# A change to a kernel

A Trainium2 kernel in raw Bass. Each change is traced through the code before it is run; then its result is given, and at the end why.

## The inputs

From the reference program:

~~~python
D_MODEL = 4096
BATCH = 1
SEQ = 256
DEPTH = 1
HEAD_DIM = 128
Q_BLOCK = 128
SUPER_LEN = 1024
ROPE_THETA = 10000.0
NORM_EPS = 1e-6
SB_HEADS = 4
DSA_HEADS = 4
DSA_KV_HEADS = 1
DSA_IDX_HEADS = 4
DSA_IDX_DIM = 64
DSA_TOPK = 256
NSA_HEADS = 4
NSA_KV_HEADS = 1
NSA_CMP_LEN = 32
NSA_CMP_STRIDE = 16
NSA_SLC_LEN = 32
NSA_N_SEL = 8
NSA_WINDOW = 512
NSA_FORCED_SCORE = 1e4
DIL_PATTERNS = ((128, 1), (512, 4), (2048, 16))
DIL_GROUPS = len(DIL_PATTERNS)
DIL_HEADS_PER_GROUP = 2
DIL_MAX_WINDOW = max(w for w, _ in DIL_PATTERNS)
N_BRANCHES = 4
GATE_RANK = 256
PEER_HEADS = 8
PEER_N_KEYS = 64
PEER_EXPERTS = PEER_N_KEYS ** 2
PEER_KEY_DIM = 128
PEER_TOPK = 16
SB_W = SB_HEADS * HEAD_DIM
DSA_Q_W = DSA_HEADS * HEAD_DIM
DSA_KV_W = DSA_KV_HEADS * HEAD_DIM
DSA_IQ_W = DSA_IDX_HEADS * DSA_IDX_DIM
NSA_Q_W = NSA_HEADS * HEAD_DIM
NSA_KV_W = NSA_KV_HEADS * HEAD_DIM
DIL_Q_W = DIL_GROUPS * DIL_HEADS_PER_GROUP * HEAD_DIM
DIL_KV_W = DIL_HEADS_PER_GROUP * HEAD_DIM
def setup_inputs(seed: int = 0) -> dict:
    key = jax.random.key(seed)
    ks = jax.random.split(key, 16)
    def nrm(k, shape, scale):
        return jax.random.normal(k, shape, jnp.float32) * scale
    return {
        'x': nrm(ks[0], (BATCH, SEQ, D_MODEL), 1.0),
        'norm_mix': 1.0 + nrm(ks[1], (DEPTH, D_MODEL), 0.02),
        'w_in': nrm(ks[2], (DEPTH, D_MODEL, IN_WIDTH), D_MODEL ** -0.5),
        'qk_gain': 1.0 + nrm(ks[3], (DEPTH, N_QK_GAINS, HEAD_DIM), 0.02),
        'nsa_pe': nrm(ks[4], (DEPTH, 2, NSA_CMP_LEN, HEAD_DIM), 0.1),
        'nsa_w1': nrm(ks[5], (DEPTH, 2, NSA_CMP_LEN, HEAD_DIM, HEAD_DIM), (NSA_CMP_LEN * HEAD_DIM) ** -0.5),
        'nsa_w2': nrm(ks[6], (DEPTH, 2, HEAD_DIM, HEAD_DIM), HEAD_DIM ** -0.5),
        'gate_down': nrm(ks[7], (DEPTH, D_MODEL, GATE_RANK), D_MODEL ** -0.5),
        'gate_up': nrm(ks[8], (DEPTH, N_BRANCHES, GATE_RANK, D_MODEL), GATE_RANK ** -0.5),
        'w_branch': nrm(ks[9], (DEPTH, BRANCH_WIDTH, D_MODEL), SB_W ** -0.5),
        'w_out': nrm(ks[10], (DEPTH, D_MODEL, D_MODEL), D_MODEL ** -0.5),
        'norm_ffn': 1.0 + nrm(ks[11], (DEPTH, D_MODEL), 0.02),
        'peer_wq': nrm(ks[12], (DEPTH, D_MODEL, PEER_HEADS * PEER_KEY_DIM), D_MODEL ** -0.5),
        'peer_subkeys': nrm(ks[13], (DEPTH, PEER_HEADS, 2, PEER_N_KEYS, PEER_KEY_DIM // 2), (PEER_KEY_DIM // 2) ** -0.5),
        'peer_u': nrm(ks[14], (DEPTH, PEER_EXPERTS, D_MODEL), D_MODEL ** -0.5),
        'peer_v': nrm(ks[15], (DEPTH, PEER_EXPERTS, D_MODEL), (PEER_HEADS * PEER_TOPK) ** -0.5),
    }
def setup_inputs(seed=0):
    import zlib
    import numpy as np
    out = dict(_drawn_inputs(seed))
    spreads = {}
    factors = {'norm_mix': 3.2, 'qk_gain': 8.0, 'nsa_pe': 3.708, 'norm_ffn': 23.199}
    for name, (base, spread) in spreads.items():
        noise = np.random.default_rng([zlib.crc32(name.encode()), seed]).standard_normal(out[name].shape)
        drawn = base * np.exp(spread * noise) if base else spread * noise
        out[name] = __import__('jax').numpy.asarray(drawn.astype(out[name].dtype))
    for name, factor in factors.items():
        out[name] = (out[name] * factor).astype(out[name].dtype)
    return out
~~~

## The kernel

This version passes the check below. Parts that the changes do not touch are left out, as marked.

~~~python
from dataclasses import dataclass
import numpy as np
import concourse.bass as bass
from concourse import mybir
F32 = mybir.dt.float32
F32R = mybir.dt.float32r
BF16 = mybir.dt.bfloat16
U32 = mybir.dt.uint32
ALU = mybir.AluOpType
ACT = mybir.ActivationFunctionType
AX = mybir.AxisListType.X
P = 128
S = 256
NT = S // P
D = 4096
KT = D // P
HD = 128
# ... lines 18 to 26 left out
A_Q, A_V = 3920, 4944
NCOL = 5456
# ... lines 29 to 43 left out
RING = 4
LEAD = RING - 1
CPG = KT // 2
GRP = D // 512
# ... lines 48 to 55 left out
CH_WQ = CH_OUT + GRP * CPG
CH_U = CH_WQ + 2 * CPG
# ... lines 58 to 75 left out
OUT_PAIRS = (Pair(0, CH_OUT, FAST[4:], 0), Pair(1, CH_OUT + 2 * CPG, FAST, 2))
# ... lines 77 to 96 left out
NCMP = (S - 32) // 16 + 1
PH, PK = 8, 16
KB = 1024
NX2 = 24
HOT = 8
ROUNDS = S // HOT
B_READY, C_READY, D_READY, A_READY = 51, 83, 131, 179
NORM_AT = {"b": 52, "c": 91, "d": 132}
# ... lines 105 to 111 stand in the diff
CMP_PART = (0, 1, 2, 3, 4, 5, 6, 7, 14, 15, 12, 13, 8, 9, 10, 11)
CMP_LOAD = {30: "a", 32: "b", 34: "c", 46: "d"}
CMP_SPLIT = [33 + 2 * k if k < 8 else 72 + 2 * (k - 8) for k in range(16)]
CMP_B = 66
CMP_HID = (69, 70, 83, 91)
CMP_OUT = 95
# ... lines 118 to 124 stand in the diff
CONST_AT = 22
WARM = 13
ROWS_AT, SQUARES_X, FIRST_OUT = (18, 20, 23, 25), (22, 24, 27, 29), 31
SQUARES_H = (CH_WQ + 5, CH_WQ + 8, CH_WQ + 10, CH_WQ + 13)
ROW_WIDTHS = ((0, 1, 16), (1, 2, 8), (3, 4, 4), (7, 8, 2), (15, 1, 1))
NPAIR = sum(n * w for _, n, w in ROW_WIDTHS)
# ... lines 131 to 144 left out
def key_count(br, h, part):
    return NCMP if (br, part) == ("c", 0) else (h + 1) * P
# ... lines 147 to 152 left out
def fast_count(pair, kp):
    return pair.first_t + pair.fast.index(kp)
def first_part(br, part):
# ... lines 156 to 161 stand in the diff
    RG0 = XT0 + 64 * KB
    MG0 = RG0 + 12 * RING * KB
    CN0 = MG0 + 32 * KB
    def at(name, shape, dt, off):
        return nc.alloc_sbuf_tensor_at(name, shape, dt, offset=off)
# ... lines 167 to 177 left out
    xt_raw = at("xt_raw", [P, KT, S], F32, MG0)
    rows = at("rows", [P, NT, D], F32, MG0)
    feat = {"c": at("feat_c", [P, 6, S], F32, MG0), "b": at("feat_b", [P, 7, S], F32, MG0 + 8 * KB),
            "d": at("feat_d", [P, 8, S], F32, MG0 + 8 * KB), "a": at("feat_a", [P, 8, S], F32, XT0),
# ... lines 182 to 187 stand in the diff
    rope_tmp = at("rope_tmp", [P, 8 * HD], F32, MG0 + 28 * KB)
    ident = const("ident", [P, P])
    g_mix = const("g_mix", [P, KT])
# ... lines 191 to 193 left out
    proj = const("proj", [P, NT, NCOL])
    row = NCOL * 4
    def over(name, shape, col):
        first = PJ0 + col * 4 // 512 * 512
        second = PJ0 + (row + col * 4 + (0 if col else 511)) // 512 * 512
# ... lines 199 to 206 left out
    mix_d = [nc.dram_tensor(f"mix_blocks{i}", (4, 32, 4, 256), F32, kind="Internal").ap() for i in range(2)]
    causal = const("causal", [P, NT, S])
    cmp_bp = at("cmp_bp", [P, 2, 32, 3, NCMP], BF16, cursor[0])
    cmp_zero = at("cmp_zero", [P, P], BF16, cursor[0] + 2 * 32 * 3 * NCMP * 2)
    head_blk, head_in, head_d = {}, {}, {}
    for b, to in (("c", [MG0 + 8 * KB]), ("d", [PJ0 + i * row + in_cols(9).start * 4 for i in range(2)]),
                  ("a", [XT0 + 40 * KB])):
        _, _, heads, parts = BLOCKED[b]
        n = heads // parts
        head_blk[b] = [at(f"head_blk_{b}{i}", [P, 4, n, NT, 32], F32, to[i]) for i in range(parts)]
        head_in[b] = [at(f"head_in_{b}{i}", [P, 4, n * NT, 32], F32, to[i]) for i in range(parts)]
        head_d[b] = nc.dram_tensor("head_blocks_" + b, (parts, 4, 32, 4, n * 64), F32, kind="Internal").ap()
# ... lines 219 to 221 left out
    gains = const("gains", [P, 8, HD])
    cmp_mask = const("cmp_mask", [P, NT, NCMP])
    pe_t = const("pe_t", [P, 2, 32])
    cmp_w2 = const("cmp_w2", [P, 2, P])
    cmp_b = const("cmp_b", [P, 2, 32, NCMP])
    cmp_h = const("cmp_h", [P, 2, NCMP])
    def cmp_at(i):
        if i >= 14:
            return PJ0 + (i - 14) * row + in_cols(4).start * 4
        return MG0 + 2 * KB * (i - (8 if 8 <= i < 12 else 1 if i >= 12 else 0))
# ... lines 232 to 298 left out
    out_s_raw = at("out_s_raw", [P, 4, 4, P], F32, MG0 + 24 * KB)
    out_s_hi = [at(f"out_s_hi{g}", [P, 4, 4 - 2 * g, P], F32R, PJ0 + (32 - 16 * g) * KB) for g in range(2)]
    out_s_lo = [at(f"out_s_lo{g}", [P, 4, 4 - 2 * g, P], F32R, PJ0 + (40 - 20 * g) * KB) for g in range(2)]
    out_t_raw = at("out_t_raw", [P, 2, 2, 512], F32, MG0 + 8 * KB)
    out_t_hi = at("out_t_hi", [P, 2, 2, 512], F32R, MG0 + 24 * KB)
    out_t_lo = at("out_t_lo", [P, 2, 2, 512], F32R, PJ0 + 8 * KB)
    out_sums = [at(f"out_sums{i}", [P, 512], F32, MG0 + (8 + 2 * i) * KB) for i in range(2)]
# ... lines 306 to 316 left out
    nsa_gate, top8, k_ms, k_rstd = piece(24), piece(8), piece(1, NCMP), piece(1, NCMP)
    soft_den, soft_inv = piece(16), piece(16)
    acc = nc.alloc_psum_tensor("acc", [P, 2, NT, 512], F32)
    side = nc.alloc_psum_tensor("side", [P, 4, 512], F32)
    def sems(*names):
        return [nc.alloc_semaphore(n) for n in names]
# ... lines 323 to 332 left out
    cmp_p1, cmp_r1, cmp_p2, cmp_split, cmp_summed = sems("cmp_p1", "cmp_r1", "cmp_p2", "cmp_split", "cmp_summed")
# ... lines 334 to 337 left out
    head_ms_done, head_rstd_done, heads_ready = sems("head_ms_done", "head_rstd_done", "heads_ready")
    turned, turned_copied = sems("turned", "turned_copied")
    head_blocked, head_stored, head_moved, head_copied = sems(
        "head_blocked", "head_stored", "head_moved", "head_copied")
    z_turned, z_hi_done, z_lo_done = sems("z_turned", "z_hi_done", "z_lo_done")
# ... lines 343 to 348 stand in the diff
        "cmp_square", "cmp_rstd", "cmp_normed", "cmp_turned", "cmp_ready")
    stick_scores, stick_soft, stick_masked = sems("stick_scores", "stick_soft", "stick_masked")
# ... lines 351 to 369 left out
    dve_chain, act_chain, pool_chain = sems("dve_chain", "act_chain", "pool_chain")
# ... lines 371 to 394 left out
    def head_parts(br):
        return sum(BLOCKED[b][3] for b in list(BLOCKED)[:list(BLOCKED).index(br) + 1])
    def flat(ap):
        return ap.rearrange("p a b -> p (a b)")
# ... lines 399 to 426 left out
    ROW_END = {n: CH_OUT + {0: 2 * CPG, 1: 2 * CPG + 20, 2: 4 * CPG, 3: 4 * CPG + 10}.get(n, (n + 1) * CPG)
# ... lines 428 to 430 left out
    for n in range(GRP):
        for j in range(2):
            at_slot = {NX2 // 4: CH_WQ + LEAD, GRP - 1: CH_WQ + 11}.get(n, ROW_END[n] + LEAD + 9)
# ... lines 434 to 440 left out
    with nc.Block() as block:
        @block.sync
        def _(sp):
# ... lines 444 to 524 left out
        def _(pe):
# ... lines 526 to 617 left out
            def turn_z():
                pe.wait_ge(cmp_ready, 1)
                evacuated(pe, (Z_COL + 2 * P - FIRST - 1) // 512 + 1)
                for h in range(NT):
                    for b in range(2):
                        mm = pe.transpose(side[:, 2, (2 * h + b) * P:(2 * h + b + 1) * P],
                                          proj[:, h, Z_COL + b * P:Z_COL + (b + 1) * P], ident[:])
                mm.then_inc(z_turned, 1)
            def index_scores(h):
# ... lines 627 to 629 left out
                q, nk = feat["i"], (h + 1) * P
                for i in range(4):
                    half = slice(64 * (i % 2), 64 * (i % 2) + 64)
                    mm = pe.matmul(side[:, i % 2, (i // 2) * S:(i // 2) * S + nk],
                                   q[half, i // 2, tile_rows(h)], q[half, 2, 0:nk], start=True, stop=True)
                mm.then_inc(index_ready, 1)
            def cmp_hidden_part(q):
# ... lines 637 to 640 left out
                pe.wait_ge(cmp_split, 4 * q + 4)
                if q % 2 == 0:
                    w = q // 2
                    pe.matmul(cmp_sums(w), cmp_zero[:], cmp_bp[:, w, 0:2].rearrange("p l b n -> p (l b n)")[:, 0:5 * NCMP],
                              start=True, stop=False)
                for k in range(4 * q, 4 * q + 4):
                    w, l0 = CMP_PART[k] // 8, 4 * (CMP_PART[k] % 8)
                    for l in range(4):
                        for p in range(3):
                            o = cmp_sums(w)[:, p * NCMP:(p + 3) * NCMP]
                            mm = pe.matmul(o, cmp_pc[k % 8][:, p, l, :], flat(cmp_bp[:, w, l0 + l]),
                                           start=False, stop=(k % 8 == 7 and l == 3 and p == 2))
                mm.then_inc(cmp_hidden, 1)
            def cmp_second():
                pe.wait_ge(cmp_act, 1)
                for w in range(2):
                    mm = pe.matmul(side[0:NCMP, 2, 128 * (w + 1):128 * (w + 2)], cmp_h[:, w, :], cmp_w2[:, w, :],
                                   start=True, stop=True)
                mm.then_inc(cmp_out, 1)
            def cmp_turn():
                pe.wait_ge(cmp_normed, 1)
                pe.transpose(side[:, 2, 64:64 + NCMP], k_cmp[:], ident[0:NCMP, 0:NCMP]).then_inc(cmp_turned, 1)
# ... lines 663 to 671 stand in the diff
                    pe.wait_ge(head_copied, head_parts(br))
                f = feat[br]
                if br == "b":
# ... lines 675 to 682 left out
                nk = key_count(br, h, part)
                for r, (q, key) in enumerate(pairs):
                    mm = pe.matmul(side[:, r // 2, (r % 2) * S:(r % 2) * S + nk], f[:, q, tile_rows(h)],
                                   key[:, 0:nk], start=True, stop=True)
                mm.then_inc(scores_ready, 1)
            def turn_probs(i):
                br, h, part = PASSES[i]
                nk = key_count(br, h, part)
                probs = probs_of[h]
                pe.wait_ge(probs_ready, i + 1)
                for s in range(2 if nk > P else 1):
                    for r in range(2 if br == "d" else 4):
                        mm = pe.transpose(side[0:min(nk, P), s, r * P:(r + 1) * P],
                                          probs[:, 3 * r if br == "d" else r, s * P:min((s + 1) * P, nk)], ident[:])
# ... lines 697 to 703 stand in the diff
                        pe.wait_ge(out_lo_done, done)
                if (br, part) == ("c", 0):
                    mm = pe.matmul(side[:, 3, :], v_cmp[:], probs_t[0:NCMP, 0, :, :], start=False, stop=True)
                elif br == "d":
                    for hs in range(2):
# ... lines 709 to 719 stand in the diff
                pe.wait_ge(head_copied, head_parts("a"))
# ... lines 721 to 727 stand in the diff
                        mm = pe.matmul(side[:, 2 * u + r, s * S:S + s * P],
                                       feat["a"][:, 4 + 2 * u + r, tile_rows(s)], feat["a"][:, 2 * u + r, s * P:S],
                                       start=True, stop=True)
# ... lines 731 to 743 left out
            def stick_values(u):
                pe.wait_ge(stick_weights, u + 1)
                for r in range(2):
                    for s in range(2):
                        col = A_V + (2 * u + r) * HD
                        mm = pe.matmul(side[:, 2 * u, r * S + s * P:(r + 1) * S], proj[:, s, col:col + HD],
                                       stick_e[u][:, r, s * S:S + s * P], start=(s == 0), stop=(s == 1))
                mm.then_inc(stick_out, 1)
            def turn_queries(n):
                evacuated(pe, GN_WQ + n // 2)
                pe.wait_ge(xt_lo_done, 2 * KT)
                for r in range(2):
                    for h in range(NT):
                        mm = pe.transpose(side[:, n, r * S + h * P:r * S + (h + 1) * P],
                                          peer_q[:, h, (2 * n + r) * HD:(2 * n + r + 1) * HD], ident[:])
# ... lines 759 to 777 left out
            def scatter(n):
# ... lines 779 to 782 left out
                for t in range(HOT):
                    b, c = divmod(t, HOT // 2)
                    mm = pe.matmul(side[:, 2 * (n % 2) + b, c * 96:(c + 1) * 96], hot_c[n % 3][:, t, :],
                                   flat(hot_q[:, n % 3, t]), start=True, stop=True)
                mm.then_inc(scattered, 1)
            def between(s):
                for n, t in enumerate(TURNS):
# ... lines 790 to 799 left out
                if s == CMP_OUT + 6:
                    cmp_turn()
# ... lines 802 to 810 stand in the diff
                if s in STICK_SUM:
                    stick_cumulate(STICK_SUM.index(s))
# ... lines 813 to 988 left out
        def _(act):
# ... lines 990 to 992 left out
            def hi(chunk, slot, width, m4):
# ... lines 994 to 996 left out
                nc.scalar.activation(w_hi[:, slot, 0:width], w_raw[:, slot, 0:width], ACT.Copy).then_inc(hi_ready, 1)
# ... lines 998 to 1009 left out
            def evacuate_in(g):
                act.wait_ge(chunk_used, g * CPG + CPG)
                act.wait_ge(rstd_ready, 1)
                if g == 4:
                    act.wait_ge(cmp_split, 10)
                if g == 5:
                    act.wait_ge(cmp_hidden, 4)
                if g == 9:
                    act.wait_ge(head_copied, head_parts("d"))
                for h in range(NT):
                    e = nc.scalar.activation(proj[:, h, in_cols(g)], acc[:, g % 2, h, 0:in_width(g)],
                                             ACT.Copy, scale=rstd_x[:, h:h + 1])
                e.then_inc(bank_free[g % 2], 1)
            def copy_turned(n):
                _, b, br, blocks = TURNS[n]
                act.wait_ge(turned, n + 1)
                if br == "b":
                    act.wait_ge(cmp_split, 8)
                nc.scalar.activation(flat(feat[br][:, blocks[0]:blocks[-1] + 1, :]), side[:, b, 0:len(blocks) * S],
                                     ACT.Copy).then_inc(turned_copied, 1)
            def copy_heads(br):
                _, _, heads, parts = BLOCKED[br]
                n = heads // parts
                for i in range(parts):
# ... lines 1034 to 1039 stand in the diff
            def z_hi():
                act.wait_ge(z_turned, 1)
                nc.scalar.activation(zt[0][:].rearrange("p a b c -> p (a b c)"), side[:, 2, :], ACT.Copy)\
                    .then_inc(z_hi_done, 1)
            def nsa_gates():
                evacuated(act, 2)
                act.wait_ge(attn_loaded, 96)
                nc.scalar.activation(nsa_gate.rearrange("p (a b) -> p a b", b=12), proj[:, :, B_CG:B_CG + 12],
                                     ACT.Sigmoid).then_inc(nsa_gate_ready, 1)
            def load_cmp(n):
                if n in "ab":
                    act.wait_ge(squares_done, 4)
                if n == "d":
                    act.wait_ge(cmp_split, 4)
# ... lines 1054 to 1057 left out
            def cmp_first(k):
# ... lines 1059 to 1062 left out
                nc.scalar.activation(flat(cmp_pc[k % 8][:, 0]), flat(cmp_raw[part]), ACT.Copy).then_inc(cmp_p1, 1)
            def cmp_next(k):
                act.wait_ge(cmp_r1, k + 1)
                nc.scalar.activation(flat(cmp_pc[k % 8][:, 1]), flat(cmp_raw[CMP_PART[k]]), ACT.Copy)\
# ... lines 1067 to 1070 left out
            def exponentials(i):
                br, h, part = PASSES[i]
                nk = key_count(br, h, part)
                probs = probs_of[h]
                act.wait_ge(row_max_ready, i + 1)
                for r in range(6 if br == "d" else 4):
                    m = r // 3 if br == "d" else r
                    e = nc.scalar.activation(probs[:, r, 0:nk], probs[:, r, 0:nk], ACT.Exp,
# ... lines 1079 to 1097 stand in the diff
                nc.scalar.activation(flat(ot[br][0][:, h]), side[:, 3, 0:MIX_K[br] * P], ACT.Copy)\
                    .then_inc(out_hi_done, 1)
            def stick_flat(t):
                return flat(t[:])
            def stick_scale(u):
                act.wait_ge(stick_scores, u + 1)
                then(nc.scalar.activation(stick_z[u][:], side[:, 2 * u:2 * u + 2, 0:STICK_W], ACT.Copy, scale=SCALE))
# ... lines 1105 to 1114 left out
            def stick_out_hi(u):
                act.wait_ge(stick_out, u + 1)
                nc.scalar.activation(ot["a"][0][:, :, 2 * u:2 * u + 2, :],
                                     side[:, 2 * u, :].rearrange("p (r h t) -> p h r t", r=2, h=NT), ACT.Copy)\
# ... lines 1119 to 1127 left out
            def mix_hi(n):
                act.wait_ge(mix_moved[n % 2], 16 * (n // 2 + 1))
                for j in range(2):
                    k = 4 * n + 2 * j
                    nc.scalar.activation(
                        xt_hi[:, k:k + 2, :].rearrange("p k (h a j) -> p k h a j", h=NT, a=4),
                        mix_t[n % 2][:, :, j].rearrange("p a k h j -> p k h a j"), ACT.Copy).then_inc(xt_hi_done, 1)
            def h_hi(q):
# ... lines 1136 to 1139 left out
                for j in range(2):
                    e = nc.scalar.activation(by_block(h_tile(k + j)[0]), row_part(q, j), ACT.Copy,
# ... lines 1142 to 1190 left out
            def copy_keys(n):
                act.wait_ge(key_scores, n + 1)
                for h in range(NT):
                    nc.scalar.activation(key_s[:, h, 4 * n:4 * n + 4].rearrange("p r i c -> p i r c"),
                                         side[:, 2 * n:2 * n + 2, h * S:(h + 1) * S]
                                         .rearrange("p i (r c) -> p i r c", c=64), ACT.Copy).then_inc(act_copied, 1)
# ... lines 1197 to 1209 left out
            def put_gates(n):
# ... lines 1211 to 1213 left out
                nc.scalar.activation(put_into(n), put_part(n, 0), ACT.Copy)\
                    .then_inc(gates_hi, 1)
            def wmat_hi_part(q):
                act.wait_ge(wmat_ready, q + 1)
                nc.scalar.activation(flat(xt_hi[:, 2 * q:2 * q + 2, :]), flat(wmat[:, 2 * q:2 * q + 2, :]), ACT.Copy)\
                    .then_inc(wmat_hi, 1)
            def between(s):
# ... lines 1221 to 1233 left out
                for n, t in enumerate(TURNS):
                    if s == t[0] + LEAD:
                        copy_turned(n)
                for br, (_, at_slot, _, _) in BLOCKED.items():
                    if s == at_slot:
# ... lines 1239 to 1249 left out
                if s == CMP_HID[-1] + LEAD + 1:
                    cmp_gelu()
# ... lines 1252 to 1260 stand in the diff
                if s in STICK_EXPS:
                    stick_exps(STICK_EXPS.index(s))
# ... lines 1263 to 1305 left out
            def t_hi_part(pair, kp):
                n = fast_count(pair, kp)
                raw, hi_tile, _ = t_tiles[pair in OUT_PAIRS]
                if n:
                    act.wait_ge(t_used, n)
                for d in range(2):
                    act.wait_ge(t_made, 2 * n + d + 1)
                    nc.scalar.activation(flat(hi_tile[:, d]), flat(raw[:, d]), ACT.Copy).then_inc(t_hi_done, 1)
            def hi_half(chunk, slot):
                act.wait_ge(raw_loaded[slot], raw_parts(chunk // RING) * 16)
                act.wait_ge(chunk_used, chunk - (RING - 1))
                nc.scalar.activation(w_hi[:, slot, 512:1024], w_raw[:, slot, 512:1024], ACT.Copy).then_inc(hi_ready, 1)
            def s_hi_part(i):
                act.wait_ge(s_made, 3)
                act.wait_ge(wmat_lo, NF)
                nc.scalar.activation(s_hi[:, 2 * i:2 * i + 2].rearrange("p i q t -> p (i q t)"),
                                     s_raw[:, 2 * i:2 * i + 2].rearrange("p i q t -> p (i q t)"),
                                     ACT.Copy).then_inc(s_hi_done, 1)
            def out_s_hi_part(g):
                act.wait_ge(s_made, g + 1)
                for i in range(2):
                    nc.scalar.activation(out_s_hi[g][:, 2 * i:2 * i + 2],
                                         out_s_raw[:, 2 * i:2 * i + 2, 0:4 - 2 * g, :], ACT.Copy).then_inc(s_hi_done, 1)
            act.wait_ge(g_mix_loaded, 16)
            for s in range(CH_F):
                if s < CPG:
                    act.wait_ge(xt_loaded[s], 16)
                    for k in (2 * s, 2 * s + 1):
                        nc.scalar.activation(xt_hi[:, k, :], xt_raw[:, k, :], ACT.Copy, scale=g_mix[:, k:k + 1])\
# ... lines 1335 to 1353 left out
        def _(dve):
# ... lines 1355 to 1362 left out
            def norm_piece(br, i):
# ... lines 1364 to 1367 left out
                heads = proj[:, h, c0:c0 + normed * HD].rearrange("p (a b) -> p a b", b=HD)
                roped = proj[:, h, c0:c0 + roped_n * HD].rearrange("p (a b) -> p a b", b=HD)
                if i < 2:
                    evacuated(dve, {"b": 2, "c": 4, "d": 7}[br])
                    dve.wait_ge(attn_loaded, 96)
                    tmp = rope_tmp[:, 0:normed * HD].rearrange("p (a b) -> p a b", b=HD)
                    if n:
                        dve.wait_ge(head_ms_done, n)
                    then(nc.vector.tensor_tensor(tmp, heads, heads, ALU.mult))
                    nc.vector.tensor_reduce(ms, tmp, AX, ALU.add).then_inc(head_ms_done, 1)
                elif i < 4:
                    dve.wait_ge(head_ms_done, n + 1)
                    dve.wait_ge(head_rstd_done, n + 1)
                    then(nc.vector.tensor_tensor(heads, heads, rstd.unsqueeze(2).broadcast_to([P, normed, HD]),
                                                 ALU.mult))
                    for a, b, g in spans:
                        e = nc.vector.tensor_tensor(heads[:, a:b, :], heads[:, a:b, :],
                                                    gains[:, g, :].unsqueeze(1).broadcast_to([P, b - a, HD]), ALU.mult)
                    then(e)
                else:
                    tmp = rope_tmp[:, 0:roped_n * HD].rearrange("p (a b) -> p a b", b=HD)
# ... lines 1389 to 1394 left out
                    else:
                        both = proj[:, h, c0:c0 + roped_n * HD].rearrange("p (a b) -> p a b", b=64)
# ... lines 1397 to 1400 left out
            def read_index(h):
                dve.wait_ge(index_ready, h + 1)
                nk = (h + 1) * P
                total, one = idx_sum[:, 0:nk], idx_tmp[:, 0:nk]
                for i in range(4):
                    src = side[:, i % 2, (i // 2) * S:(i // 2) * S + nk]
                    then(nc.vector.tensor_scalar(one if i else total, src, 0.0, proj[:, h, B_IW + i:B_IW + i + 1],
# ... lines 1408 to 1411 left out
                then(nc.vector.tensor_tensor(total, total, causal[:, h, 0:nk], ALU.add))
            def select(h, last):
                nk = (h + 1) * P
                total, one = idx_sum[:, 0:nk], idx_tmp[:, 0:nk]
                for _ in range(2):
                    then(nc.vector.max(top8, total))
                    then(nc.vector.match_replace(total, top8, total, TAKEN))
                if last:
                    then(nc.vector.tensor_scalar(one, total, -2e38, NEG, ALU.is_gt, ALU.mult))
                    then(nc.vector.tensor_tensor(sel_mask[:, h, 0:nk], one, causal[:, h, 0:nk], ALU.min))
            def block_heads(br):
                _, _, heads, parts = BLOCKED[br]
                n = heads // parts
                if br == "c":
                    dve.wait_ge(scores_ready, 2)
                if br == "a":
                    evacuated(dve, NG1 - 1)
                    dve.wait_ge(chunk_used, CH_MIX)
                for i in range(parts):
                    for h in range(NT):
                        c0 = OUT_COL[br] + i * n * HD
                        e = nc.vector.transpose(
                            head_blk[br][i][:, :, :, h, :].rearrange("p b k t -> p k b t"),
                            proj[:, h, c0:c0 + n * HD].rearrange("p (k b j) -> p k b j", b=4, j=32))
                    e.then_inc(head_blocked, 1)
            def compressed_blocks():
                dve.wait_ge(turned_copied, 4)
                for w in range(2):
                    src = feat["b"][:, 5 + w, :].rearrange("p (n l) -> p l n", l=16)
                    for a in range(2):
                        e = nc.vector.tensor_tensor(
                            cmp_b[:, w, a * 16:(a + 1) * 16, :], src[:, :, a:a + NCMP],
                            pe_t[:, w, a * 16:(a + 1) * 16].unsqueeze(2).broadcast_to([P, 16, NCMP]), ALU.add)
# ... lines 1445 to 1452 left out
            def cmp_rest(k):
                dve.wait_ge(cmp_p1, k + 1)
                raw = flat(cmp_raw[CMP_PART[k]])
                nc.vector.tensor_tensor(raw, raw, flat(cmp_pc[k % 8][:, 0]), ALU.subtract).then_inc(cmp_r1, 1)
            def cmp_last(k):
                dve.wait_ge(cmp_p2, k + 1)
                nc.vector.tensor_tensor(flat(cmp_pc[k % 8][:, 2]), flat(cmp_raw[CMP_PART[k]]),
                                        flat(cmp_pc[k % 8][:, 1]), ALU.subtract).then_inc(cmp_split, 1)
            def cmp_sum():
                dve.wait_ge(cmp_hidden, 4)
                for w in range(2):
                    e = nc.vector.tensor_reduce(cmp_h[:, w, :], cmp_sums(w).rearrange("p (b n) -> p n b", n=NCMP),
                                                AX, ALU.add)
                e.then_inc(cmp_summed, 1)
            def cmp_squares():
                dve.wait_ge(cmp_out, 1)
                then(nc.vector.tensor_copy(k_cmp[:], side[0:NCMP, 2, 128:256]))
                then(nc.vector.tensor_tensor(k_sq[:], k_cmp[:], k_cmp[:], ALU.mult))
                nc.vector.tensor_reduce(k_ms, k_sq[:], AX, ALU.add).then_inc(cmp_square, 1)
            def cmp_norm():
                dve.wait_ge(cmp_rstd, 1)
                nc.vector.scalar_tensor_tensor(out=k_cmp[:], in0=k_cmp[:], scalar=k_rstd, in1=gains[0:NCMP, 3, :],
                                               op0=ALU.mult, op1=ALU.mult).then_inc(cmp_normed, 1)
            def cmp_copy():
                dve.wait_ge(cmp_turned, 1)
                nc.vector.tensor_copy(v_cmp[:], side[0:NCMP, 2, 256:384])
                nc.vector.tensor_copy(kt_cmp[:], side[:, 2, 64:64 + NCMP]).then_inc(cmp_ready, 1)
            def mask_scores(i):
                br, h, part = PASSES[i]
                nk = key_count(br, h, part)
# ... lines 1483 to 1490 stand in the diff
                    for s in range(2):
                        e = nc.vector.scalar_tensor_tensor(
                            out=probs[:, 3 * s:3 * s + 3, :], in0=banks[:, 3 * s:3 * s + 3, 0:nk],
                            scalar=SCALE, in1=dil[:, h, :, 0:nk], op0=ALU.mult, op1=ALU.add)
# ... lines 1495 to 1497 left out
                else:
                    src = side[:, 0:2, :].rearrange("p a (b c) -> p (a b) c", c=S)[:, :, 0:nk]
                    mask = sel_mask[:, h, 0:nk] if br == "b" else cmp_mask[:, h, :] if part == 0 else causal[:, h, 0:nk]
                    p = probs[:, 0:4, 0:nk]
                    then(nc.vector.scalar_tensor_tensor(
                        out=p, in0=src, scalar=SCALE, in1=mask.unsqueeze(1).broadcast_to([P, 4, nk]),
                        op0=ALU.mult, op1=ALU.add))
                    then(nc.vector.tensor_reduce(row_max[:, 0:4], p, AX, ALU.max))
                nc.vector.tensor_scalar(row_neg[:, 0:heads], row_max[:, 0:heads], -1e37, -1.0, ALU.max, ALU.mult)\
                    .then_inc(row_max_ready, 1)
            def normalise(i):
                br, h, part = PASSES[i]
                nk = key_count(br, h, part)
                probs = probs_of[h]
                heads = 2 if br == "d" else 4
# ... lines 1513 to 1516 left out
                then(nc.vector.tensor_scalar(row_den[:, 0:heads], row_den[:, 0:heads], TINY, None, ALU.max))
                then(nc.vector.reciprocal(row_inv[:, 0:heads], row_den[:, 0:heads]))
# ... lines 1519 to 1526 left out
                    q = sg[:, :, 0, :]
                else:
# ... lines 1529 to 1534 stand in the diff
                dve.wait_ge(out_hi_done, n)
                nc.vector.tensor_tensor(flat(ot[br][1][:, h]), side[:, 3, 0:MIX_K[br] * P],
                                        flat(ot[br][0][:, h]).bitcast(F32), ALU.subtract).then_inc(out_lo_done, 1)
# ... lines 1538 to 1568 left out
            def merge(s, b, n):
                before = MERGE.index(b) * GRP + n
                if before == 0:
                    dve.wait_ge(pv_done, len(PASSES))
# ... lines 1573 to 1794 left out
            def wmat_lo_part(q):
# ... lines 1796 to 1800 left out
                nc.vector.tensor_tensor(flat(xt_lo[:, 2 * q:2 * q + 2, :]), flat(wmat[:, 2 * q:2 * q + 2, :]),
                                        flat(xt_hi[:, 2 * q:2 * q + 2, :]).bitcast(F32), ALU.subtract)\
                    .then_inc(wmat_lo, 1)
            def between(s):
                for br, at_slot in NORM_AT.items():
                    i = s - at_slot
                    if 0 <= i < 8 * NORM_STEP[br] and i % NORM_STEP[br] == 0:
                        norm_piece(br, i // NORM_STEP[br])
                for br, (at_slot, _, _, _) in BLOCKED.items():
                    if s == at_slot:
                        block_heads(br)
                for h, at_slot in enumerate(INDEX_READ):
                    if s == at_slot:
                        read_index(h)
                    if at_slot < s <= at_slot + 4:
                        select(h, s == at_slot + 4)
# ... lines 1817 to 1834 left out
                for i, at_slot in enumerate(PASS_AT):
                    if s == at_slot + 3:
# ... lines 1837 to 1843 stand in the diff
                if s in STICK_ARG:
                    stick_args(STICK_ARG.index(s))
# ... lines 1846 to 1859 left out
                n, at_slot = divmod(s - CH_U - CPG, CPG)
                if 0 <= n < GRP and at_slot == BLOCK:
# ... lines 1862 to 1865 left out
                for n, at_slot in enumerate(RANKED):
                    if s == at_slot:
# ... lines 1868 to 2078 left out
        def _(pool):
# ... lines 2080 to 2089 left out
            def branch_rstd(br):
                for h in range(NT):
                    pool.wait_ge(head_ms_done, "bcd".index(br) * NT + h + 1)
                    n = HEADS[br][2]
                    rsqrt_mean(head_rstd[br, h][:, 0:n], head_ms[br, h][:, 0:n], HD).then_inc(head_rstd_done, 1)
            def move_heads(br):
                parts = BLOCKED[br][3]
                before = head_parts(br) - parts
# ... lines 2098 to 2104 left out
                            .then_inc(head_stored, 16)
                pool.wait_ge(head_stored, 64 * (before + parts))
# ... lines 2107 to 2121 stand in the diff
            pool.dma_start(tri[:], io["tri"]).then_inc(stick_loaded, 16)
            move_heads("a")
            pool.wait_ge(gate_used, len(MERGE) * GRP)
# ... lines 2125 to 2156 left out
def kernel(x, norm_mix, w_in, qk_gain, nsa_pe, nsa_w1, nsa_w2, gate_down, gate_up, w_branch, w_out,
# ... lines 2158 to 2168 left out
    col = dict(zip(names, np.split(arr["w_in"][0], np.cumsum(widths)[:-1], axis=1)))
# ... lines 2170 to 2229 left out
~~~

## The check

Each version is built for the chip and then run in the instruction-level simulator with its race detector on. The run must end, and the outputs must be finite and agree with the reference within bounds. A version can fail by a data race, a semaphore race, a deadlock, NaN or inf, wrong values, a read of memory that it has not written, or a refusal by the build. The simulator fills memory that was never written with NaN and refuses most reads of bytes that still belong to an earlier tile. The race detector takes semaphore waits and drains, with what follows from them, as order. Queue order serves between TensorE's matmuls and transposes, except in the row-tile case below; on another engine it does not order a compute instruction's write after an earlier compute instruction's read, whatever the distance. It also counts as data races, when nothing orders them, two engines on one PSUM bank and 32-partition quadrant, reads included; two matmuls from different row tiles of one tiling mode into one bank and quadrant; and two Pool instructions in which different Q7 cores both read or both write the same 16 partitions, the cores being counted from each operand's start partition. A wait on an engine's compute instruction covers its earlier compute instructions. Most reads of SBUF or PSUM bytes last written under another tensor's name are refused, padding included.

## Change 1, to the kernel above

~~~diff
--- before.py
+++ after.py
@@ -105,7 +105,7 @@
 NORM_STEP = {"b": 1, "c": 2, "d": 2}
 TURNS = [(52, 0, "i", (0,)), (53, 1, "i", (1,)), (54, 2, "i", (2,)),
          (61, 2, "b", (5, 6)), (62, 3, "b", (0, 1)), (64, 2, "b", (2, 3)), (65, 3, "b", (4,))]
-BLOCKED = {"c": (106, 113, 6, 1), "d": (147, 155, 8, 2), "a": (182, 191, 8, 1)}
+BLOCKED = {"c": (106, 113, 6, 1), "d": (148, 156, 8, 2), "a": (182, 191, 8, 1)}
 Z_TURN = 152
 INDEX_AT = (57, 64)
 INDEX_READ = (61, 70)
@@ -118,7 +118,8 @@
 PASSES = [("b", 0, 0), ("b", 1, 0),
           ("c", 0, 1), ("c", 0, 2), ("c", 0, 0), ("c", 1, 1), ("c", 1, 2), ("c", 1, 0),
           ("d", 0, 0), ("d", 1, 0)]
-PASS_AT = (75, 82, 115, 122, 129, 136, 143, 150, 161, 169)
+PASS_AT = (75, 82, 115, 121, 127, 133, 139, 145, 159, 165)
+BY_BLOCK = [i for i, (b, _, part) in enumerate(PASSES) if (b, part) != ("c", 0)]
 STICK_Z, STICK_SUM, STICK_V = (189, 205), (201, 218), (213, 225)
 STICK_ABS, STICK_EXP, STICK_LN, STICK_EXPS, STICK_HI = (192, 208), (195, 210), (198, 213), (210, 222), (216, 228)
 STICK_MASK, STICK_ARG, STICK_W_AT, STICK_LO = (200, 215), (204, 221), (212, 224), (218, 229)
@@ -156,6 +157,10 @@
     return br != "c" or part == 1
 def last_part(br, part):
     return br != "c" or part == 0
+def blocked_before(i):
+    return sum(n < i for n in BY_BLOCK)
+def turned_before(i):
+    return i - blocked_before(i)
 def build(nc, io):
     base = (nc.sbuf_base + 31) // 32 * 32
     XT0 = base
@@ -182,6 +187,12 @@
             "i": at("idx_t", [P, 3, S], F32, MG0 + 16 * KB)}
     probs_of = [at(f"probs{h}", [P, 6, (h + 1) * P], F32, MG0 + 16 * KB) for h in range(NT)]
     probs_t = at("probs_t", [P, 2, 4, P], F32, MG0 + 22 * KB)
+    probs_d = nc.dram_tensor("probs_blocks", (len(BY_BLOCK), 4, 32, 4, NT * 128), F32, kind="Internal").ap()
+    def probs_tile(i, name, to):
+        br, h, _ = PASSES[i]
+        return at(f"{name}{i}", [P, 4, h + 1, 2 if br == "d" else 4, 32], F32, to)
+    probs_blk = {i: probs_tile(i, "probs_blk", MG0 + {"b": 28, "c": 12, "d": 0}[PASSES[i][0]] * KB) for i in BY_BLOCK}
+    probs_in = {i: probs_tile(i, "probs_in", MG0 + 22 * KB) for i in BY_BLOCK}
     sel_mask = at("sel_mask", [P, NT, S], F32, MG0 + 26 * KB)
     idx_tmp = at("idx_tmp", [P, S], F32, MG0 + 28 * KB)
     idx_sum = at("idx_sum", [P, S], F32, MG0 + 29 * KB)
@@ -343,6 +354,7 @@
     index_ready, index_read, nsa_gate_ready = sems("index_ready", "index_read", "nsa_gate_ready")
     scores_ready, row_max_ready, exp_ready = sems("scores_ready", "row_max_ready", "exp_ready")
     probs_ready, probs_turned, probs_copied = sems("probs_ready", "probs_turned", "probs_copied")
+    probs_blocked, probs_stored, probs_moved = sems("probs_blocked", "probs_stored", "probs_moved")
     pv_done, out_hi_done, out_lo_done = sems("pv_done", "out_hi_done", "out_lo_done")
     cmp_blocks, cmp_hidden, cmp_act, cmp_out = sems("cmp_blocks", "cmp_hidden", "cmp_act", "cmp_out")
     cmp_square, cmp_rstd, cmp_normed, cmp_turned, cmp_ready = sems(
@@ -663,9 +675,11 @@
             def scores(i):
                 br, h, part = PASSES[i]
                 if i:
-                    pe.wait_ge(probs_copied, i)
+                    pe.wait_ge(row_max_ready, i)
                 else:
                     pe.wait_ge(index_read, 2)
+                if turned_before(i):
+                    pe.wait_ge(probs_copied, turned_before(i))
                 if br == "b":
                     pe.wait_ge(turned_copied, len(TURNS))
                 else:
@@ -697,7 +711,10 @@
                 mm.then_inc(probs_turned, 1)
             def weigh_values(i):
                 br, h, part = PASSES[i]
-                pe.wait_ge(probs_copied, i + 1)
+                if i in BY_BLOCK:
+                    pe.wait_ge(probs_moved, 16 * (blocked_before(i) + 1))
+                else:
+                    pe.wait_ge(probs_copied, turned_before(i) + 1)
                 if first_part(br, part):
                     done = sum(last_part(p[0], p[2]) for p in PASSES[:i])
                     if done:
@@ -709,11 +726,12 @@
                         for s in range(h + 1):
                             mm = pe.matmul(side[:, 3, hs * P:(hs + 1) * P],
                                            proj[:, s, D_V + hs * HD:D_V + (hs + 1) * HD],
-                                           probs_t[:, s, hs, :], start=(s == 0), stop=(s == h))
+                                           probs_in[i][:, :, s, hs, :], start=(s == 0), stop=(s == h))
                 else:
                     col = {("b", 0): B_V, ("c", 1): C_VS, ("c", 2): C_VW}[br, part]
                     for s in range(h + 1):
-                        mm = pe.matmul(side[:, 3, :], proj[:, s, col:col + HD], probs_t[:, s, :, :],
+                        mm = pe.matmul(side[:, 3, :], proj[:, s, col:col + HD],
+                                       probs_in[i][:, :, s].rearrange("p a r t -> p r a t"),
                                        start=(s == 0 and first_part(br, part)), stop=(s == h and last_part(br, part)))
                 mm.then_inc(pv_done, 1)
             def stick_z_scores(u):
@@ -721,7 +739,7 @@
                 if u:
                     pe.wait_ge(stick_arg, 1)
                 else:
-                    pe.wait_ge(probs_copied, len(PASSES))
+                    pe.wait_ge(row_max_ready, len(PASSES))
                     pe.wait_ge(out_lo_done, 6)
                 for r in range(2):
                     for s in range(2):
@@ -802,9 +820,9 @@
                 for i, at_slot in enumerate(PASS_AT):
                     if s == at_slot:
                         scores(i)
-                    if s == at_slot + 5:
+                    if s == at_slot + 5 and i not in BY_BLOCK:
                         turn_probs(i)
-                    if s == at_slot + 7:
+                    if s == at_slot + (10 if i in BY_BLOCK else 7):
                         weigh_values(i)
                 if s in STICK_Z:
                     stick_z_scores(STICK_Z.index(s))
@@ -1034,6 +1052,8 @@
                     act.wait_ge(head_moved, 16 * head_parts(br))
                     if br == "c":
                         act.wait_ge(cmp_ready, 1)
+                    if br == "d":
+                        act.wait_ge(probs_stored, 64 * blocked_before(8))
                     nc.scalar.activation(
                         feat[br][:, i * n:(i + 1) * n, :].rearrange("p k (h a t) -> p (k h) a t", h=NT, a=4),
                         head_in[br][i][:].rearrange("p a x t -> p x a t"), ACT.Copy).then_inc(head_copied, 1)
@@ -1079,19 +1099,10 @@
                                              bias=row_neg[:, m:m + 1], accum_out=row_den[:, r:r + 1])
                 e.then_inc(exp_ready, 1)
             def copy_probs(i):
-                br, h, part = PASSES[i]
-                heads = 2 if br == "d" else 4
-                act.wait_ge(probs_turned, i + 1)
-                if i:
-                    act.wait_ge(pv_done, i)
-                else:
-                    act.wait_ge(cmp_split, 12)
-                if (br, part) == ("c", 0):
-                    e = nc.scalar.activation(flat(probs_t[0:NCMP, 0, :, :]), side[0:NCMP, 0, :], ACT.Copy)
-                else:
-                    for s in range(h + 1):
-                        e = nc.scalar.activation(flat(probs_t[:, s, 0:heads, :]), side[:, s, 0:heads * P], ACT.Copy)
-                e.then_inc(probs_copied, 1)
+                act.wait_ge(probs_turned, turned_before(i) + 1)
+                act.wait_ge(pv_done, i)
+                nc.scalar.activation(flat(probs_t[0:NCMP, 0, :, :]), side[0:NCMP, 0, :], ACT.Copy)\
+                    .then_inc(probs_copied, 1)
             def out_hi(i):
                 br, h, part = PASSES[i]
                 act.wait_ge(pv_done, i + 1)
@@ -1252,9 +1263,9 @@
                 for i, at_slot in enumerate(PASS_AT):
                     if s == at_slot + 4:
                         exponentials(i)
-                    if s == at_slot + 8:
+                    if s == at_slot + 8 and i not in BY_BLOCK:
                         copy_probs(i)
-                    if s == at_slot + 10 and last_part(PASSES[i][0], PASSES[i][2]):
+                    if s == at_slot + (13 if i in BY_BLOCK else 10) and last_part(PASSES[i][0], PASSES[i][2]):
                         out_hi(i)
                 if s in STICK_ABS:
                     stick_scale(STICK_ABS.index(s))
@@ -1483,8 +1494,8 @@
                 probs = probs_of[h]
                 heads = 2 if br == "d" else 4
                 dve.wait_ge(scores_ready, i + 1)
-                if i:
-                    dve.wait_ge(probs_turned, i)
+                if turned_before(i):
+                    dve.wait_ge(probs_turned, turned_before(i))
                 if br == "d":
                     dve.wait_ge(dil_loaded, 16)
                     banks = side[:, 0:3, :].rearrange("p a (b c) -> p (a b) c", c=S)
@@ -1529,6 +1540,20 @@
                     q = probs[:, 0:4, 0:nk]
                 nc.vector.tensor_tensor(q, q, row_inv[:, 0:heads].unsqueeze(2).broadcast_to([P, heads, nk]), ALU.mult)\
                     .then_inc(probs_ready, 1)
+            def block_probs(i):
+                br, h, _ = PASSES[i]
+                nk, n = (h + 1) * P, blocked_before(i)
+                q = probs_of[h][:].rearrange("p (s g) k -> p s g k", g=3)[:, :, 0, :] if br == "d" else \
+                    probs_of[h][:, 0:4, 0:nk]
+                dve.wait_ge(probs_ready, i + 1)
+                if n:
+                    dve.wait_ge(probs_stored, 64 * n)
+                if br == "c":
+                    dve.wait_ge(head_copied, head_parts("c"))
+                for s in range(h + 1):
+                    e = nc.vector.transpose(probs_blk[i][:, :, s].rearrange("p b r t -> p r b t"),
+                                            q[:, :, s * P:(s + 1) * P].rearrange("p r (b j) -> p r b j", j=32))
+                e.then_inc(probs_blocked, 1)
             def out_lo(i):
                 br, h, part = PASSES[i]
                 n = sum(last_part(p[0], p[2]) for p in PASSES[:i + 1])
@@ -1837,7 +1862,9 @@
                         mask_scores(i)
                     if s == at_slot + 6:
                         normalise(i)
-                    if s == at_slot + 11 and last_part(PASSES[i][0], PASSES[i][2]):
+                        if i in BY_BLOCK:
+                            block_probs(i)
+                    if s == at_slot + (14 if i in BY_BLOCK else 11) and last_part(PASSES[i][0], PASSES[i][2]):
                         out_lo(i)
                 if s in STICK_MASK:
                     stick_mask(STICK_MASK.index(s))
@@ -2107,15 +2134,41 @@
                 for i in range(parts):
                     pool.dma_start(head_in[br][i][:].rearrange("p a x t -> p (a x t)"),
                                    head_d[br][i].rearrange("b j a x -> (b j) (a x)")).then_inc(head_moved, 16)
+            def probs_cols(i):
+                br, h, _ = PASSES[i]
+                return (h + 1) * (2 if br == "d" else 4) * 32
+            def move_probs(i):
+                n = blocked_before(i)
+                pool.wait_ge(probs_blocked, n + 1)
+                for a in range(4):
+                    pool.dma_start(probs_d[n][:, :, a, 0:probs_cols(i)].rearrange("b j x -> j b x"),
+                                   probs_blk[i][32 * a:32 * a + 32].rearrange("j b s r t -> j b (s r t)"))\
+                        .then_inc(probs_stored, 16)
+                pool.wait_ge(probs_stored, 64 * (n + 1))
+                if i:
+                    pool.wait_ge(pv_done, i)
+                else:
+                    pool.wait_ge(cmp_split, 12)
+                pool.dma_start(probs_in[i][:].rearrange("p a s r t -> p a (s r t)"),
+                               probs_d[n][:, :, :, 0:probs_cols(i)].rearrange("b j a x -> (b j) a x"))\
+                    .then_inc(probs_moved, 16)
             pool.wait_ge(half_ready, 1)
             row_rstd(rstd_x, ms_x, 4)
             branch_rstd("b")
+            move_probs(0)
+            move_probs(1)
             branch_rstd("c")
             pool.wait_ge(cmp_square, 1)
             rsqrt_mean(k_rstd, k_ms, HD, NCMP).then_inc(cmp_rstd, 1)
             move_heads("c")
+            move_probs(2)
+            move_probs(3)
             branch_rstd("d")
+            move_probs(5)
+            move_probs(6)
             move_heads("d")
+            move_probs(8)
+            move_probs(9)
             pool.wait_ge(chunk_used, CH_MIX)
             for s in range(NT):
                 pool.dma_start(strict[:, s * S:S + s * P], io["strict"][:, s, s * P:S]).then_inc(stick_loaded, 16)
~~~

### Trace

1. Hunks in diff order.
- BLOCKED["d"] moves to 148/156.
- PASS_AT is retimed for passes 3 to 9, and BY_BLOCK = [0,1,2,3,5,6,8,9]. `blocked_before` and `turned_before` are added.
- New DRAM `probs_d`. New SBUF `probs_blk` sits at MG0+28 KB (b), +12 KB (c), +0 (d), and `probs_in` at MG0+22 KB.
- Three semaphores are added: `probs_blocked`, `probs_stored`, `probs_moved`.
- PE: `scores` waits `row_max_ready` i and the turned copies. `weigh_values` reads `probs_in` after `probs_moved`. `stick_z_scores` waits `row_max_ready`. Turn slots are skipped for blocked passes, and weighing goes to +10.
- ACT: `copy_heads("d")` waits `probs_stored` 64*6. `copy_probs` keeps only the (c,0) form. `out_hi` goes to +13.
- DVE: the `probs_turned` count changes, `block_probs` follows `normalise`, and `out_lo` goes to +14.
- Pool: `move_probs` calls are placed between the branch rstds and head moves.

2. Layout of one blocked pass. `block_probs` transposes 32x32 blocks, so `probs_blk[32a+j, b, s, r, t]` holds the probability of query 32a+t and key 32b+j. Four DMAs write it to `probs_d[n][b, j, a, x]`. The load puts (b j) on partitions, giving `probs_in[32b+j, a, s, r, t]`. The matmul view "p a r t -> p r a t" then runs over head, then query 32a+t. That matches 512 columns for r=4, or 128 columns per head in branch d. The values are right.

3. Are the new operands legal? `nc.vector.transpose` goes SBUF to SBUF in 32x32 blocks over views of the same rank as `block_heads` uses. DMA SBUF views keep the partition in dim 0, as required. The branch d view "p (s g) k" takes heads 0 and 3 of six, the same tiles the old `3 * r` index picked. `probs_cols` gives 128 or 256 for b and c and 64 or 128 for d, within 256. Each read of `probs_in[i]` uses the name the DMA wrote.

4. Semaphore counts. Pass 0: blocked 1, stored 64, moved 16. Pass 5: n=4, so blocked 5, stored 320, moved 80. Pass 9: n=7, so 8, 512, 128. For (c,0), pass 4 has `turned_before` 0 and waits for 1; pass 7 waits for 2. PE, ACT and DVE agree on these counts. Each wait on `probs_stored` asks for everything issued so far, because Pool waits for one pass's stores before issuing the next.

5. Can the order hang? Pool runs b rstd, moves 0 and 1, c rstd, heads c, moves 2 and 3, d rstd, moves 5 and 6, heads d, moves 8 and 9. DVE blocks at 81, 88, (c norm 91 on), 121, 127, (d norm 132 on), 139, 145, heads 148, 165, 171. The order agrees. `move_probs(1)` waits `pv_done` 1, which PE gives at slot 85. `out_lo(0)` sits at DVE slot 89, after PE 85 with a ring lead of 3. No cycle appears in the printed lines.

6. Is `probs_in` at 22..26 KB free? Pass 0's load waits `cmp_split` 12, as the old `copy_probs` did, and later ones wait `pv_done` i, so the previous weighing has read the area. `copy_probs(4)` waits `pv_done` 4. This closes.

7. The c and d staging. `probs_blk` c covers 12..16 KB and meets head_blk/head_in c (8..14 KB). `dve.wait_ge(head_copied, head_parts("c"))` covers the readers. `feat["d"]` (8..16 KB) is written by ACT behind `probs_stored` 384, the full six passes. Staging d at 0..2 KB meets `feat["c"]`, last read by PE in scores(7), and DVE has waited `scores_ready` 9 by then. These close.

8. Does `mask_scores(1)` overwrite `probs_of` under the transposes of `block_probs(0)`? The transposes read at DVE slot 81 and the mask writes at 85. Between them comes `mask_scores(1)`'s wait for `scores_ready` 2: PE raised that at slot 82 after its wait for `lo_ready` 83, and DVE raised `lo_ready` 83 after the transposes. A wait on an engine's compute instruction covers its earlier compute instructions, so pass 0 is ordered.

9. The b staging at MG0+28 KB. Pass 1 has h=1, so the tile is 4*2*4*32*4 = 4096 bytes and covers 28..32 KB. `rope_tmp = at("rope_tmp", [P, 8 * HD], F32, MG0 + 28 * KB)` is 4096 bytes, the same 28..32 KB. Who writes `rope_tmp` next? `NORM_AT["c"]` is 91, so `norm_piece("c", 0)` runs `then(nc.vector.tensor_tensor(tmp, heads, heads, ALU.mult))` at DVE slot 91, and piece 1 does so at 93. Who still reads `probs_blk[1]`? DVE blocks it at 88, and Pool then issues four DMAs out of it with `.then_inc(probs_stored, 16)`, complete only at 128.

10. Does anything make DVE slot 91 wait for `probs_stored` 128? The printed waits in `norm_piece` are `evacuated(dve, 4)`, `attn_loaded` 96 and `head_ms_done` n. The first comes from ACT's evacuation, the second from loads, and the third from DVE's own branch b reductions. The only DVE wait on `probs_stored` before then is in `block_probs(1)`, for 64, which covers pass 0 alone. The next one is in `block_probs(2)` at slot 121.

11. Is there an indirect path? `out_lo(0)` at 89 waits `out_hi_done`, behind `pv_done` 1, behind `probs_moved` 16: pass 0 only. `weigh_values(1)`, which needs `probs_moved` 32, is at PE slot 92, and `out_lo(1)` is at DVE 96. DVE's chunk ring at slot 91 reaches back to PE chunks before 92. Pool's `branch_rstd("c")` follows `move_probs(1)`, but its `head_rstd_done` is awaited only from piece 2 on, after pieces 0 and 1 have written the buffer. Lines 1364 to 1367 are left out; they are unchanged, and so cannot name the new semaphores. The path stays open.

12. Branch d's norm from 132 also writes `rope_tmp`, but passes 2, 3, 5 and 6 stage at 12 KB and pass 1's stores were waited for at slot 121. The open place is branch c's norm alone.

13. Forecast: the DVE write of `rope_tmp` at slots 91 and 93 is unordered against the Pool-issued DMA reads of `probs_blk[1]` over 28..32 KB. The Trainium skill's DMA page says data has moved only once the full completion count arrives, and no printed DVE wait before those writes asks for that count. Wrong values could follow if the write overtook the read, but the detector meets the unordered pair first. Layout, counts and the other overlaps close.

Verdict before the run: it fails with a data race (chance of passing: 8 in 100).

### Result

The version failed with a data race.

~~~text
RaceCondition: Single-core race (core 0)
WRITE(rope_tmp_83) without proper synchronization with prior op READ(probs_blk1_65) that updates probs_stored to 80, but this WRITE only waited on probs_stored >= 64. The prior op is SDMA packets on SWDGE queue 0 (qPoolDynamic) engines 0,1,2,3,4,5,6,7,8,9,10,11,12,13,14,15 (#5 on engine 0).
Prior Instruction I-19642 :  PL DMACopy wait:S[probs_blocked]>=2 out=[dt.float32@probs_blocks_set+131072:[[1024, 32], [32768, 4], [1, 256]]] in=[dt.float32@probs_blk1_65_set:[[1024, 32], [256, 4], [1, 256]]] queue=qPoolDynamic mode=Copy oob_is_err=True cce_op=AluOpType.bypass single_packet=False ant_dge_precooked=False  update:S[probs_stored]+=16
Current Instruction I-16161 : DVE TensorTensor wait:S[head_ms_done]>=2 out=[dt.float32@rope_tmp_83_set:[[1024, 128], [1, 768]]] in=[dt.float32@proj_88_set+1360:[[10912, 128], [1, 768]], dt.float32@proj_88_set+1360:[[10912, 128], [1, 768]]] op=AluOpType.mult  update:S[dve_chain]++1
~~~

## Trying a fix

Steps 9 to 11 found this fault. READ(probs_blk1_65) is the first of pass 1's four stores, raising `probs_stored` to 80; WRITE(rope_tmp_83), with `head_ms_done`>=2 and 768 columns, is branch c's first square, knowing only 64. The norm must wait for 128. Step 8's ordering covers pass 0 alone, so `mask_scores` also waits for `probs_blocked`.

~~~diff
--- before.py
+++ after.py
@@ -1381,4 +1381,6 @@
                 if i < 2:
                     evacuated(dve, {"b": 2, "c": 4, "d": 7}[br])
+                    if br == "c":
+                        dve.wait_ge(probs_stored, 64 * blocked_before(2))
                     dve.wait_ge(attn_loaded, 96)
                     tmp = rope_tmp[:, 0:normed * HD].rearrange("p (a b) -> p a b", b=HD)
@@ -1497,4 +1499,6 @@
                 if turned_before(i):
                     dve.wait_ge(probs_turned, turned_before(i))
+                if blocked_before(i):
+                    dve.wait_ge(probs_blocked, blocked_before(i))
                 if br == "d":
                     dve.wait_ge(dil_loaded, 16)
~~~

Count 128 covers all four reads of `probs_blk[1]` before slot 91. Pool reaches it after `probs_blocked` 2, raised at DVE slot 88, and `cmp_split` 12, which PE already needs at slot 83, so no cycle appears. The `probs_blocked` wait asks only for earlier DVE work and orders the transposes before the next mask. The retimed later passes rest partly on left-out lines, so a hidden second fault is the main risk. Chance of passing: 77 in 100.

The patched version passed the check.

The run confirms that the `probs_stored` 128 wait, which precedes branch c's squares, closes the reported race and adds no deadlock; the patched version was not run on a chip. It cures the fault, and gives up the overlap of pass 1's stores with that norm. A wait in piece 0 alone would do, since DVE keeps that order. The `probs_blocked` hunk was not tested alone and is not proven needed.

## Why change 1 failed

The deciding rule comes from the Trainium skill's DMA page: a DMA is known to be finished only at its full semaphore count. Before the change the printed users of the bytes from 28 KB on, between the index selection and branch d's norm, were DVE's own, so no DMA read had to be awaited there. In `mask_scores` the old wait for `probs_turned` i ordered each mask after the earlier pass. A chip has no other order here either, so a late store could send rope squares as probabilities. Chip not run.

The trace in hindsight. The forecast was right. Steps 9 to 11 decided it, and they hold: the 4096-byte overlap at 28 KB, the store counts above 64 unawaited, and the reach of DVE's waits before slot 91. The message shows a multiply that waits for `head_ms_done` 2, which is piece 0, and so settles the doubt about the omitted head of `norm_piece`. Step 8 rests on `lo_ready` waits that are not printed, and it tests pass 0 alone. The same question for later passes, such as block at 121 against mask at 124, was not traced, so step 13's "the other overlaps close" goes further than the work. No printed wait in `mask_scores(3)` covers the transposes of `block_probs(2)`. The patched version adds one on `probs_blocked`, but the runs do not settle whether that pair was a fault: the message names only the `rope_tmp` one, and the passing run had both hunks in it.

To carry over. When a new staging tile that DMAs read is laid over an existing scratch buffer, list every later writer of those bytes and check that the write is ordered, by its engine's own wait or through another engine's, after the full store count of that very pass, not of the pass before.
